# A change to a kernel

A Trainium2 kernel in raw Bass. Each change is traced through the code before it is run; then its result is given, and at the end why.

## The inputs

From the reference program:

~~~python
D_MODEL = 1024
BATCH = 1
SEQ = 256
DEPTH = 2
N_MIXERS = 2
N_A_LAYERS = (DEPTH + N_MIXERS - 1) // N_MIXERS
N_B_LAYERS = DEPTH // N_MIXERS
ATTN_HEAD_DIM = 128
ATTN_HEADS = D_MODEL // ATTN_HEAD_DIM
MOBA_BLOCK = 256
MOBA_TOPK = 3
Q_CHUNK = 128
ROPE_THETA = 10000.0
SSM_EXPAND = 2
SSM_D_INNER = SSM_EXPAND * D_MODEL
SSM_HEAD_DIM = 64
SSM_HEADS = SSM_D_INNER // SSM_HEAD_DIM
SSM_GROUPS = 8
SSM_HEADS_PER_GROUP = SSM_HEADS // SSM_GROUPS
SSM_STATE = 128
SSM_CONV = 4
SSM_CHUNK = 128
SSM_CONV_DIM = SSM_D_INNER + 2 * SSM_GROUPS * SSM_STATE
SSM_IN_DIM = SSM_D_INNER + SSM_CONV_DIM + SSM_HEADS
D_FF = 2816
EPS = 1e-6
DEPTH_2 = 1
HG_HEADS = 8
HG_DK = 128
HG_DV = D_MODEL // HG_HEADS
HG_CHUNK = 64
RET_HEADS = 8
RET_DV = D_MODEL // RET_HEADS
RET_DK = RET_DV // 2
RET_CHUNK = 128
ROPE_BASE = 10000.0
HG_Q = HG_HEADS * HG_DK
HG_V = HG_HEADS * HG_DV
RET_Q = RET_HEADS * RET_DK
RET_V = RET_HEADS * RET_DV
D_IN = sum(SPLITS)
_drawn_inputs = setup_inputs
def setup_inputs(seed=0):
    out = dict(first_inputs(seed))
    for name, value in second_inputs(seed + 1).items():
        if name != "x":
            out[name + "_2"] = value
    return out
def setup_inputs(seed=0):
    import zlib
    import numpy as np
    out = dict(_drawn_inputs(seed))
    spreads = {}
    factors = {'attn_q_norm': 4.641,
     'attn_k_norm': 5.414,
     'ssm_conv_b': 3.041,
     'norm_g_2': 6.492,
     'b_ada_2': 6.115,
     'hg_lb_logits_2': 8.0,
     'hg_norm_g_2': 8.0,
     'ret_norm_g_2': 8.0}
    for name, (base, spread) in spreads.items():
        noise = np.random.default_rng([zlib.crc32(name.encode()), seed]).standard_normal(out[name].shape)
        drawn = base * np.exp(spread * noise) if base else spread * noise
        out[name] = __import__('jax').numpy.asarray(drawn.astype(out[name].dtype))
    for name, factor in factors.items():
        out[name] = (out[name] * factor).astype(out[name].dtype)
    return out
~~~

## The kernel

This version passes the check below. Parts that the changes do not touch are left out, as marked.

~~~python
from contextlib import ExitStack
import numpy as np
import concourse.bass as bass
from concourse import mybir
F32 = mybir.dt.float32
R32 = mybir.dt.float32r
I32 = mybir.dt.int32
U32 = mybir.dt.uint32
ALU = mybir.AluOpType
ACT = mybir.ActivationFunctionType
X_AXIS = mybir.AxisListType.X
P = 128
SEQ = 256
TT = SEQ // P
D = 1024
# ... lines 16 to 19 left out
EPS = 1e-6
# ... lines 21 to 35 left out
HG_C = 64
LEVELS = 6
RH = 8
RDK = 64
RHALF = RDK // 2
SLOTS = 3
# ... lines 42 to 49 left out
def first_constants():
    i = np.arange(P)
    ident = np.eye(P)
# ... lines 53 to 63 left out
def second_constants():
# ... lines 65 to 81 left out
    keep = np.broadcast_to((np.arange(SEQ) % HG_C != 0) * 1.0, (P, SEQ))
# ... lines 83 to 99 left out
FIRST_UNIT, UNITS = {}, 0
for _name, _n in STAGES:
    FIRST_UNIT[_name] = UNITS
# ... lines 103 to 105 left out
def build(nc, w, out):
    with ExitStack() as ctx:
        sems = {}
        def sem(name):
            if name not in sems:
                sems[name] = ctx.enter_context(nc.semaphore(name))
            return sems[name]
        counts = {}
        def in_order(engine, name):
            def order(*instructions):
                for i in instructions:
                    i.then_inc(sem(name), 1)
                counts[name] = counts.get(name, 0) + len(instructions)
                engine.wait_ge(sem(name), counts[name])
# ... lines 120 to 126 left out
        def keep(name, shape, dt=F32):
            t, top[0] = at(top[0], name, shape, dt)
            return t
# ... lines 130 to 135 left out
        x = keep("x", [P, TT, D])
        hT_hi = keep("hT_hi", [P, KD, SEQ], R32)
        hT_lo = keep("hT_lo", [P, KD, SEQ], R32)
        raw = keep("raw", [P, SLOTS, UNIT])
        w_hi = keep("w_hi", [P, SLOTS, UNIT], R32)
        w_lo = keep("w_lo", [P, SLOTS, UNIT], R32)
        ffn_tiles = top[0]
        silu_g = keep("silu_g", [P, TT, FC])
        hid = keep("hid", [P, TT, FC])
        last_hidT_hi, _ = at(ffn_tiles, "last_hidT_hi", [P, 2, SEQ], R32)
        last_hidT_lo, _ = at(ffn_tiles + 4 * TT * FC, "last_hidT_lo", [P, 2, SEQ], R32)
        hidT_hi = keep("hidT_hi", [P, 2, SEQ], R32)
        hidT_lo = keep("hidT_lo", [P, 2, SEQ], R32)
# ... lines 149 to 155 stand in the diff
        gate2 = keep("gate2", [P, D])
        mod_cols = keep("mod_cols", [P, 16])
        gain2 = keep("gain2", [P, KD])
        silu_c = keep("silu_c", [P, KD])
        table_use = keep("table_use", [P, 1])
        WORK = top[0]
        psum = ctx.enter_context(nc.psum_tensor("psum", [P, 8, 512], F32))
# ... lines 163 to 165 left out
        ident, ones = c1("ident"), c1("ones")
# ... lines 167 to 178 left out
        xn = norm("xn", [P, TT, D])
# ... lines 180 to 244 left out
        ada = zoned("sum", "ada", [P, 3 * D], offset=12 * D)
# ... lines 246 to 257 left out
        out_a = zoned("key", "out_a", [P, TT, D])
# ... lines 259 to 272 left out
        scaled = zoned("key", "scaled", [P, TT, D])
        const2 = r("const2", [P, SECOND_W])
        rot = r("rot", [P, 3, RH, RHALF])
        gain_row = r("gain_row", [P, D])
# ... lines 277 to 297 left out
        def split_hi(act, unit, step=0, per=0):
            if unit >= UNITS:
                return
            n, slot, turn = place(unit, step, per)
            act.wait_ge(sem(f"landed_{slot}"), 16 * PARTS * (turn + 1))
            if unit >= SLOTS:
                act.wait_ge(sem("unit_used"), n - (SLOTS - 1))
            act.activation(w_hi[:, slot, :], raw[:, slot, :], ACT.Copy).then_inc(sem("hi_ready"), 1)
# ... lines 306 to 327 left out
        def pair_banks(c):
            b = 2 * (c % 2)
            return (b, b + 1)
        def linear_unit(pe, unit, k0, tiles, a_hi, a_lo, banks, ready=None):
            hi, lo = use_unit(pe, unit)
            for kk in range(4):
# ... lines 334 to 336 left out
                for t in range(TT):
# ... lines 338 to 341 left out
                    m = pe.matmul(to, b, hi[:, kk, :], start=False, stop=k == tiles - 1)
            m.then_inc(sem("unit_used"), 1)
        def linear_chunk(pe, unit, k0s, a_hi, a_lo, banks, ready=None):
            for j, k0 in enumerate(k0s):
                linear_unit(pe, unit + j, k0, k0s[-1] + 4, a_hi, a_lo, banks, ready)
        def turned_chunk(pe, unit, banks, ready=None, between=None):
            for j in range(2):
                hi, lo = use_unit(pe, unit + j)
                for kk in range(4):
                    k = 4 * j + kk
                    if ready:
                        pe.wait_ge(sem(ready[0]), ready[1] + k + 1)
                    for c in range(4):
                        to = psum[:, banks[c // 2], (c % 2) * SEQ:(c % 2 + 1) * SEQ]
                        a, b = hi[:, kk, c * P:(c + 1) * P], lo[:, kk, c * P:(c + 1) * P]
                        pe.matmul(to, a, hT_hi[:, k, :], start=k == 0 and c % 2 == 0, stop=False, skip_group_check=True)
                        pe.matmul(to, a, hT_lo[:, k, :], start=False, stop=False, skip_group_check=True)
                        m = pe.matmul(to, b, hT_hi[:, k, :], start=False, stop=k == KD - 1, skip_group_check=True)
                m.then_inc(sem("unit_used"), 1)
# ... lines 361 to 366 left out
        def squares(act, n):
            for h in range(2):
                for t in range(TT):
                    if n:
                        act.wait_ge(sem("x_added"), 4 * (n - 1) + 2 * h + t + 1)
# ... lines 372 to 378 stand in the diff
            if not deferred:
                squares(act, n)
                act.wait_ge(sem("rstd"), n + 1)
                for cs in HALVES:
                    act.activation(xn[:, 1, cs], x[:, 1, cs], ACT.Copy, scale=rstd[:, 1:2]).then_inc(sem("xn_1"), 1)
            if gain:
                hT_hi_tiles(act, n, gain, range(KD))
            if deferred:
                squares(act, n)
            split_hi(act, late_unit)
        def hT_hi_tiles(act, n, gain, ks):
            for k in ks:
                act.wait_ge(sem("xT"), KD * n + (k | 1) + 1)
                act.activation(hT_hi[:, k, :], turned_x(n, k), ACT.Copy, scale=col(gain[0], gain[1] + k))\
                   .then_inc(sem("hT_hi"), 1)
        def hT_lo_tiles(dve, n, gain, ks):
            for k in ks:
                dve.wait_ge(sem("hT_hi"), KD * n + (k | 1) + 1)
                dve.scalar_tensor_tensor(hT_lo[:, k, :], turned_x(n, k), col(gain[0], gain[1] + k),
# ... lines 398 to 406 stand in the diff
            if not deferred:
                dve.wait_ge(sem("rstd"), n + 1)
                for cs in HALVES:
                    dve.tensor_scalar(xn[:, 0, cs], x[:, 0, cs], rstd[:, 0:1], None, ALU.mult).then_inc(sem("xn_0"), 1)
# ... lines 411 to 419 left out
        def norm_pe(pe, n, deferred, xn_before=0):
            for k in range(KD):
                for t in range(TT):
                    if k % 4 == 0:
                        if not deferred:
                            pe.wait_ge(sem(f"xn_{t}"), xn_before + k // 4 + 1)
                        elif n:
                            pe.wait_ge(sem("x_added"), 4 * (n - 1) + 2 * (k // 4) + t + 1)
                        else:
                            pe.wait_ge(sem("x_in"), 16 * TT)
                    m = pe.transpose(psum[:, turned_x_bank(n, k), (k % 2) * SEQ + t * P:(k % 2) * SEQ + (t + 1) * P],
                                     (x if deferred else xn)[:, t, k * P:(k + 1) * P], ident)
# ... lines 432 to 466 left out
        def ffn_pe(pe, f, n, before_last=None):
            u0 = FIRST_UNIT[f]
            def gate_up(u, c, step=0, per=0, first=False, banks=GU_BANKS):
                for h in range(2):
                    if u + h:
                        hi, lo = use_unit(pe, u + h, step, per)
                    else:
                        hi, lo = (part[:, 0, :].rearrange("p (k n) -> p k n", k=4) for part in (w_hi, w_lo))
                    if h == 0 and not first and banks == GU_BANKS:
                        pe.wait_ge(sem("ffn_hid"), TT * (NFC * FFNS.index(f) + c))
                    for kk in range(4):
                        k = 4 * h + kk
                        if u + h == 0 and kk < 3:
                            pe.wait_ge(sem("first_lo"), kk + 1)
# ... lines 481 to 490 left out
                    m.then_inc(sem("unit_used"), 1)
                    if h == 0 and banks == SECOND_GU_BANKS:
                        turn(0)
            def down(u, c, step=0, per=0, first=False, last=False, ks=(0, 1)):
# ... lines 495 to 497 left out
                hi = w_hi[:, slot, :].rearrange("p (k n) -> p k n", k=2)
                lo = w_lo[:, slot, :].rearrange("p (k n) -> p k n", k=2)
                if last:
                    for h in range(2):
                        cs = slice(512 * h, 512 * h + 512)
                        for t in range(TT):
# ... lines 504 to 509 left out
                            m.then_inc(sem("unit_used" if h and t else "down_part"), 1)
# ... lines 511 to 522 left out
                if k == 1:
                    m.then_inc(sem("unit_used"), 1)
# ... lines 525 to 546 left out
        def ffn_act(act, f, n):
            u0 = FIRST_UNIT[f]
            def gate(u, c, step=0, per=0, first=False, banks=GU_BANKS):
                act.wait_ge(sem("unit_used"), place(u, step, per)[0] + 1)
# ... lines 551 to 581 left out
        def ffn_dve(dve, f, before_last=None):
# ... lines 583 to 590 left out
            def turned(c, hi=hidT_hi, lo=hidT_lo):
                dve.wait_ge(sem("ffn_hidT_hi"), NFC * FFNS.index(f) + c + 1)
                dve.tensor_tensor(lo[:, :, :], psum[:, 2, :].rearrange("p (k n) -> p k n", k=2),
                                  hi[:, :, :].bitcast(F32), ALU.subtract).then_inc(sem("ffn_hidT"), 1)
# ... lines 595 to 615 left out
            for h in range(2):
                cs = slice(512 * h, 512 * h + 512)
                for t in range(TT):
                    if h and t:
                        dve.wait_ge(sem("unit_used"), u0 + 3 * NFC)
                    else:
                        dve.wait_ge(sem("down_part"), 3 * FFNS.index(f) + 2 * h + t + 1)
                    dve.scalar_tensor_tensor(x[:, t, cs], psum[:, 4 + 2 * t + h, :], 0.5, x[:, t, cs],
                                             ALU.mult, ALU.add).then_inc(sem("x_added"), 1)
# ... lines 625 to 667 left out
        def ada_pool(pool):
# ... lines 669 to 687 left out
            pool.tensor_tensor(ada[0:1, :], ada[0:1, :], b_ada[:, :], ALU.add).then_inc(sem("ada"), 1)
# ... lines 689 to 691 left out
        def start_pe(pe):
# ... lines 693 to 697 left out
            pe.transpose(psum[:, 5, 0:n], rows_in[0:n, :], ident[0:n, 0:n]).then_inc(sem("rows_turned"), 1)
            norm_pe(pe, 0, True)
            keep_busy(pe, BUSY_AFTER_X)
        def other_vectors_pe(pe):
# ... lines 702 to 704 left out
            pe.transpose(psum[:, 3, P:2 * P], taps_in[:, :], ident).then_inc(sem("rows_turned"), 1)
# ... lines 706 to 759 left out
        def rope_tables_dve(dve):
            dve.wait_ge(sem("trig"), 1)
            sin, cos = trig[:, 0, :, :], trig[:, 1, :, :]
            for g, name in enumerate(("q", "k")):
                for part, half, table, sign, h in (("cos", 0, cos, 1.0, 0), ("cos", 1, cos, 1.0, 1),
                                                   ("sin", 0, sin, -1.0, 1), ("sin", 1, sin, 1.0, 0)):
                    gain = gains[:, g:g + 1, h * HALF:(h + 1) * HALF].broadcast_to([P, TT, HALF])
                    dve.scalar_tensor_tensor(rope_c[name, part][:, :, half, :], table, sign, gain, ALU.mult, ALU.mult)\
                       .then_inc(sem("rope_tables"), 1)
        def gate2_pe(pe):
            pe.wait_ge(sem("ada"), 1)
            for h in range(2):
                m = pe.matmul(psum[:, h, :], ones, ada[:, 2 * D + 512 * h:2 * D + 512 * (h + 1)],
                              start=True, stop=True)
            m.then_inc(sem("mod_ready"), 1)
        def gate2_dve(dve):
# ... lines 776 to 784 stand in the diff
            dve.tensor_copy(mod_cols[:, :], psum[:, 3, 0:2 * KD]).then_inc(sem("mod_read"), 1)
            dve.wait_ge(sem("mod_read"), 2)
            dve.scalar_tensor_tensor(gain2[:, :], mod_cols[:, KD:2 * KD], 1.0, col("norm_g_2", 0, KD),
# ... lines 788 to 790 left out
        QKV_COLUMNS = (0, D, 512, D + 512, 2 * D, 2 * D + 512)
# ... lines 792 to 798 left out
        def attn_sp(sp):
            u = FIRST_UNIT["qkv"]
            for c, n0 in enumerate(QKV_COLUMNS):
# ... lines 802 to 805 left out
        def load_by_rows(sp, stage, name):
            u = FIRST_UNIT[stage]
            for j, (k0, n) in enumerate(BY_ROWS):
                load_unit(sp, u + j, [(raw_unit((u + j) % SLOTS)[:, k:k + 2, :], src)
                                      for k, src in halves_of(name, k0, 512 * n)])
        def attn_pe(pe):
# ... lines 812 to 822 left out
            def wo_tile(j, k):
                n = BY_ROWS[j][1]
                hi, lo = use_unit(pe, u + j)
# ... lines 826 to 832 left out
                if k % 4 == 3:
                    m.then_inc(sem("unit_used"), 1)
# ... lines 835 to 877 left out
        def attn_act(act):
# ... lines 879 to 881 left out
            for i in range(12):
# ... lines 883 to 885 left out
                if i % 2:
                    act.wait_ge(sem("unit_used"), u + i + 1)
# ... lines 888 to 892 left out
                    if c < ROPED:
# ... lines 894 to 896 left out
                        act.activation(qk_sq[:, :, :], to, ACT.Square).then_inc(sem("qk_sq"), 1)
# ... lines 898 to 910 left out
        def head_slot_act(act, slot):
# ... lines 912 to 929 left out
            if h is not None:
# ... lines 931 to 933 left out
                for t in range(TT):
                    act.activation(prob[:, h % 2, SEEN[t]], psum[:, 5, SEEN[t]], ACT.Exp,
                                   bias=bias_s[:, h, t:t + 1], scale=q_scale(h)[:, t:t + 1],
                                   accum_out=sum_s[:, h, t:t + 1]).then_inc(sem("exps"), 1)
# ... lines 938 to 954 left out
        def attn_dve(dve):
# ... lines 956 to 975 left out
            for h in range(2):
                dve.wait_ge(sem("unit_used"), u + 3 + h)
# ... lines 978 to 1015 left out
        def prob_dve(dve, slot):
            order = in_order(dve, "vector_order")
            h = head_in(slot, 3)
            if h is not None:
                dve.wait_ge(sem("oT_hi"), h + 1)
                to, hi = (o[h // 4][:, h % 4, :] for o in (oT_lo, oT_hi))
                dve.tensor_tensor(to, psum[:, 7, 0:SEQ], hi.bitcast(F32), ALU.subtract).then_inc(sem("oT"), 1)
# ... lines 1023 to 1029 left out
        def add_to_x(dve, stage, units, banks):
            u = FIRST_UNIT[stage]
            for h in range(2):
                for j in range(units - 1):
                    split_lo(dve, u + units * h + j + SLOTS)
                dve.wait_ge(sem("unit_used"), u + units * (h + 1))
# ... lines 1036 to 1038 left out
        def add_half(dve, h, banks):
            cs = slice(512 * h, 512 * h + 512)
            for t in range(TT):
                dve.tensor_tensor(x[:, t, cs], psum[:, banks[t], :], x[:, t, cs], ALU.add).then_inc(sem("x_added"), 1)
# ... lines 1043 to 1069 left out
        def ssm_pe(pe):
            keep_busy(pe, BUSY_BEFORE_XN)
            norm_pe(pe, 4, False)
            def step_sizes():
# ... lines 1074 to 1081 left out
                m.then_inc(sem("unit_used"), 1)
# ... lines 1083 to 1108 left out
            def z_unit(j):
# ... lines 1110 to 1114 left out
                hi, lo = use_unit(pe, FIRST_UNIT["ssm_z"] + j)
# ... lines 1116 to 1122 left out
                m.then_inc(sem("unit_used"), 1)
# ... lines 1124 to 1132 left out
            def outputs(i):
# ... lines 1134 to 1138 left out
                parts = ([(cross[:, g % 2, :, :], 0)] if t else []) + [(cum(i), t)]
                for hh in range(HPG):
                    for n, (weights, rows) in enumerate(parts):
                        for half in range(2):
                            ts = slice(64 * half, 64 * half + 64)
# ... lines 1144 to 1191 left out
        def ssm_act(act):
# ... lines 1193 to 1211 left out
            for c in range(CHUNKS):
                if c == DT_CHUNK:
                    act.wait_ge(sem("unit_used"), FIRST_UNIT["ssm_dt"] + 1)
# ... lines 1215 to 1226 left out
                act.wait_ge(sem("unit_used"), u + 2)
# ... lines 1228 to 1257 left out
            def group_squares(q):
                act.wait_ge(sem("y_gated"), q + 1)
                for t in range(TT):
                    for g in (2 * q, 2 * q + 1):
                        cs = slice(GW * g, GW * (g + 1))
                        act.activation(z[:, t, cs], y[:, t, cs], ACT.Square, accum_out=y_ss[:, t, g:g + 1])\
                           .then_inc(sem("y_ss"), 1)
            def group_scale(q):
                act.wait_ge(sem("y_rstd"), q + 1)
                for t in range(TT):
                    for g in (2 * q, 2 * q + 1):
                        cs = slice(GW * g, GW * (g + 1))
                        act.activation(y[:, t, cs], y[:, t, cs], ACT.Copy, scale=y_rstd[:, t, g:g + 1])\
                           .then_inc(sem("y_scaled"), 1)
# ... lines 1272 to 1275 left out
            def turned_y(q):
                for k in range(4 * q, 4 * q + 4):
                    act.wait_ge(sem("y_turned"), (k | 1) + 1)
                    act.activation(yT_hi[:, k, :], y_bank(k), ACT.Copy, scale=col("ssm_norm", k))\
                       .then_inc(sem("yT_hi"), 1)
            for j in range(ITEMS // 2 + 1):
                q = j // 2
                if j < ITEMS // 2 and j % 2:
                    act.wait_ge(sem("unit_used"), FIRST_UNIT["ssm_z"] + j + 1)
                    act.activation(z[:, :, 512 * q:512 * (q + 1)], psum[:, 0:TT, :], ACT.Copy).then_inc(sem("z"), 1)
                if j < ITEMS // 2:
                    split_hi(act, FIRST_UNIT["ssm_z"] + j + SLOTS)
# ... lines 1288 to 1298 left out
                if j in (5, 6):
                    group_squares(j - 5)
                if j == 7:
                    group_scale(0)
# ... lines 1303 to 1316 stand in the diff
        def y_bank(k):
            b = 2 + 2 * (k // 4 % 2) + k % 4 // 2
            return psum[:, b, (k % 2) * SEQ:(k % 2 + 1) * SEQ]
        def ssm_pool(pool):
# ... lines 1321 to 1332 left out
            def group_rstd(q):
                gs = slice(2 * q, 2 * q + 2)
                pool.wait_ge(sem("y_ss"), 4 * (q + 1))
                order(pool.tensor_scalar(y_ms[:, :, gs], y_ss[:, :, gs], 1.0 / GW, EPS, ALU.mult, ALU.add))
# ... lines 1337 to 1362 left out
        def ssm_dve(dve):
# ... lines 1364 to 1444 left out
            def lo_of_y(q):
                for k in range(4 * q, 4 * q + 4):
                    dve.wait_ge(sem("yT_hi"), (k | 1) + 1)
                    dve.scalar_tensor_tensor(yT_lo[:, k, :], y_bank(k), col("ssm_norm", k),
                                             yT_hi[:, k, :].bitcast(F32), ALU.mult, ALU.subtract)\
                       .then_inc(sem("yT"), 1)
# ... lines 1451 to 1462 left out
            for j in range(ITEMS // 2 + 1):
# ... lines 1464 to 1468 left out
                if j:
                    finish(2 * j - 2)
                    if j == ITEMS // 2:
                        dve.wait_ge(sem("ssm_out"), ITEMS)
                        lo_of_y(0)
# ... lines 1474 to 1478 left out
                        split_lo(dve, FIRST_UNIT["ssm_z"] + SLOTS)
                else:
                    split_lo(dve, FIRST_UNIT["ssm_z"] + j - 1 + SLOTS)
# ... lines 1482 to 1490 stand in the diff
            for j in range(2, 6):
                split_lo(dve, u + j + SLOTS)
            dve.wait_ge(sem("unit_used"), u + 6)
            add_half(dve, 0, OUT_BANKS[0])
            split_lo(dve, u + 6 + SLOTS)
            dve.wait_ge(sem("unit_used"), u + 8)
# ... lines 1497 to 1501 left out
        NT = len(TURNED)
        TICKS = 2 * (len(CHUNKS2) - NT)
        STEPS = 2 * (LEVELS + 1)
        K_ROWS, STATES_12, STATE_3, OUT_A, RET_TURN, RET_SCORES, RET_STATE, OUT_B = range(STEPS + 3, STEPS + 11)
        def second_sp(sp):
            u = FIRST_UNIT["in2"]
            for c, n0 in enumerate(CHUNKS2):
# ... lines 1509 to 1512 left out
            load_by_rows(sp, "out2", "w_out_2")
            for t in range(TT):
                sp.wait_ge(sem(f"final_{t}"), 2)
                sp.dma_start(out[0, t * P:(t + 1) * P, :], xn[:, t, :]).then_inc(sem("stored"), 16)
            sp.wait_ge(sem("stored"), 16 * TT)
        def second_pe(pe):
            mod_pe(pe)
# ... lines 1520 to 1525 stand in the diff
                turned_chunk(pe, u + 2 * c, pair_banks(c), ("hT", KD * 6) if c == 0 else None)
            for i in range(TICKS):
                c, j = NT + i // 2, i % 2
                if j == 0:
                    pe.wait_ge(sem("in2_out"), c - 1)
# ... lines 1531 to 1536 stand in the diff
                        pe.matmul(to, a, hi[:, kk, :], start=k == 0, stop=False)
                        pe.matmul(to, a, lo[:, kk, :], start=False, stop=False)
# ... lines 1539 to 1566 stand in the diff
            level = i // 2 - 1
            if i % 2 == 0 and 0 <= level <= LEVELS:
                pe.wait_ge(sem("hg_pair" if level else "hg_k"), 4 * level if level else 2)
                if level >= 2:
                    pe.wait_ge(sem("hg_att"), 2 * (level - 1))
                a, b = (hg_pair, hg_pair) if level else (hg_k, hg_q)
                for h in range(HEADS):
                    half, hh = divmod(h, 4)
                    for t in range(TT):
                        at_ = (hh * TT + t) * HG_C
                        for c in range(2):
                            cs = slice(t * P + c * HG_C, t * P + (c + 1) * HG_C)
                            m = pe.matmul(psum[c * HG_C:(c + 1) * HG_C, level_bank(level, half), at_:at_ + HG_C],
# ... lines 1580 to 1582 left out
            if i == K_ROWS:
                pe.wait_ge(sem("hg_decayed"), 2)
                pe.wait_ge(sem("hg_att"), STEPS)
                for n in range(HEADS * TT):
                    h, t = divmod(n, TT)
                    m = pe.transpose(psum[:, 4 + n // 4, n % 4 * P:(n % 4 + 1) * P],
                                     hg_k[:, h, t * P:(t + 1) * P], ident)
# ... lines 1590 to 1602 left out
            if i == OUT_A:
                pe.wait_ge(sem("hg_decayed"), 1)
                def from_state(c, h):
                    rows = slice(c % 2 * HG_C, (c % 2 + 1) * HG_C)
                    bank = psum[rows, 4 + 2 * (c // 2) + h // 4, h % 4 * P:(h % 4 + 1) * P]
# ... lines 1608 to 1624 left out
            if i == RET_TURN:
                pe.wait_ge(sem("out_a"), TT)
# ... lines 1627 to 1633 left out
            if i == RET_SCORES:
                pe.wait_ge(sem("ret_T"), 4)
                for n in range(RH * TT):
                    j, odd, t = n // 4, n // 2 % 2, n % 2
                    rows, ts = slice(odd * RDK, (odd + 1) * RDK), slice(t * P, (t + 1) * P)
                    at_ = j % 2 * SEQ + t * P
                    m = pe.matmul(psum[:, 4 + 2 * odd + j // 2, at_:at_ + P], ret_T[rows, j, 1, ts],
                                  ret_T[rows, j, 0, ts], start=True, stop=True)
# ... lines 1642 to 1650 left out
            if i == OUT_B:
                pe.wait_ge(sem("ret_state"), 1)
                pe.wait_ge(sem("ret_q_cross"), 1)
                for t in range(TT):
                    for h in range(RH):
                        bank = psum[:, 4 + 2 * t + h % 2, h // 2 * P:(h // 2 + 1) * P]
                        m = pe.matmul(bank, ret_att[:, h * TT + t, :], ret_v[:, t, h * P:(h + 1) * P],
                                      start=h < 2, stop=t == 0, skip_group_check=True)
                    for h in range(RH if t else 0):
                        rows = slice(h % 2 * RDK, (h % 2 + 1) * RDK)
                        bank = psum[:, 4 + 2 * t + h % 2, h // 2 * P:(h // 2 + 1) * P]
                        m = pe.matmul(bank, ret_q_cross[rows, h // 2, :], ret_state[rows, h // 2, :],
                                      start=False, stop=True, skip_group_check=True)
                    m.then_inc(sem("out_b_ready"), 1)
        def second_loads(act):
            act.dma_start(const2[:, :], w["second_constants"]).then_inc(sem("const2_in"), 16)
            act.dma_start(gain_row[:, :], w["hg_norm_g_2"][0].partition_broadcast(P)).then_inc(sem("gain_a_in"), 16)
# ... lines 1668 to 1674 stand in the diff
                act.activation(h_tmp[:, k, :], turned_x(6, k), ACT.Identity, bias=mod_cols[:, k:k + 1],
                               scale=gain2[:, k:k + 1]).then_inc(sem("h_act"), 1)
            def hi_of_h(k):
                act.wait_ge(sem("h_act" if k & 2 else "h_dve"), 2 * (k // 4) + k % 2 + 1)
                act.activation(hT_hi[:, k, :], h_tmp[:, k, :], ACT.Copy).then_inc(sem("hT_hi"), 1)
            for k in (0, 4):
                hi_of_h(k)
                modulated(k + 2)
                hi_of_h(k + 1)
# ... lines 1684 to 1689 stand in the diff
            def leave(c):
                act.wait_ge(sem("unit_used"), u + 2 * c + 2)
                n0, b = CHUNKS2[c], pair_banks(c)[0]
                src = psum[:, b:b + 2, :]
                cs = slice(n0 % D, n0 % D + 512)
# ... lines 1695 to 1710 left out
                else:
                    n = 2 * (n0 >= GB) + (n0 % D) // 512
# ... lines 1713 to 1715 left out
            for c in range(NT):
                split_hi(act, u + 2 * c + SLOTS)
                leave(c)
                split_hi(act, u + 2 * c + 1 + SLOTS)
            for half in range(2):
                act.wait_ge(sem("hg_f"), 4 * half + 4)
                act.wait_ge(sem("hg_k"), half + 1)
                hs = slice(4 * half, 4 * half + 4)
                act.activation(hg_b[:, hs, :], hg_b[:, hs, :], ACT.Ln).then_inc(sem("hg_log"), 1)
            def hi_of_m(half):
                for k in range(4 * half, 4 * half + 4):
                    act.wait_ge(sem("m_turned"), (k | 1) + 1)
                    act.activation(mT_hi[:, k, :], psum[:, 4 + k // 2, (k % 2) * SEQ:(k % 2 + 1) * SEQ], ACT.Copy)\
                       .then_inc(sem("mT_hi"), 1)
            for i in range(TICKS):
                second_act_tick(act, i)
                if i == TICKS - 1:
                    hi_of_m(0)
                    leave(NT + i // 2)
                split_hi(act, u + 2 * NT + i + SLOTS)
                if i % 2 and i < TICKS - 1:
# ... lines 1737 to 1743 stand in the diff
                act.activation(xn[:, t, 0:512], scaled[:, t, 0:512], ACT.Copy, scale=rstd[:, t:t + 1])\
                   .then_inc(sem(f"final_{t}"), 1)
        def second_act_tick(act, i):
# ... lines 1747 to 1769 left out
            if i == OUT_A + 1:
                for t in range(TT):
                    act.wait_ge(sem("out_a_ready"), t + 1)
                    act.activation(out_a[:, t, :].rearrange("p (b n) -> p b n", b=2), psum[:, 4 + 2 * t:6 + 2 * t, :],
                                   ACT.Copy).then_inc(sem("out_a"), 1)
                for t in range(TT):
                    act.wait_ge(sem("out_a"), TT)
                    act.activation(square_a[:, t, :], out_a[:, t, :], ACT.Square).then_inc(sem("square_a"), 1)
# ... lines 1778 to 1786 left out
            if i == OUT_B + 1:
# ... lines 1788 to 1793 left out
                for t in range(TT):
                    act.wait_ge(sem("out_b"), TT)
                    act.activation(square_b[:, t, :], out_b[:, t, :], ACT.Square).then_inc(sem("square_b"), 1)
        def second_pool(pool):
# ... lines 1798 to 1800 left out
            for s in range(2, STEPS):
                level, half = divmod(s, 2)
# ... lines 1803 to 1806 left out
                pool.wait_ge(sem("hg_b"), 4 * half + 4)
# ... lines 1808 to 1832 left out
            for h in range(2):
                cs = slice(512 * h, 512 * (h + 1))
                pool.wait_ge(sem("gated"), h + 1)
                pool.tensor_tensor(gate_a[:, :, cs], gate_a[:, :, cs], across_tokens(gain_row[:, cs]), ALU.mult)\
# ... lines 1837 to 1846 left out
            pool.dma_start(gain_row[:, :], w["ret_norm_g_2"][0].partition_broadcast(P)).then_inc(sem("gain_in"), 16)
            pool.wait_ge(sem("gain_in"), 16)
            pool.wait_ge(sem("in2_out"), NT + 12)
            for h in range(2):
                cs = slice(512 * h, 512 * (h + 1))
                pool.tensor_tensor(gate_b[:, :, cs], gate_b[:, :, cs], across_tokens(gain_row[:, cs]), ALU.mult)\
                    .then_inc(sem("gained"), 1)
            head_rstd_pool(pool, 1)
            pool.wait_ge(sem("gained"), 4)
            pool.dma_start(gain_row[:, :], w["final_g_2"][0].partition_broadcast(P)).then_inc(sem("gain_in"), 16)
# ... lines 1857 to 1865 stand in the diff
        def head_rstd_pool(pool, a):
            pool.wait_ge(sem("head_ss"), TT * (a + 1))
            order = in_order(pool, "gpsimd_order")
            order(pool.tensor_scalar(head_ms[:, a, :], head_ss[:, a, :], 1.0 / HD, EPS, ALU.mult, ALU.add))
            pool.tensor_tensor(head_rstd[:, a, :], head_ms[:, a, :], neg_half[:, 0:TT * HEADS], ALU.pow)\
                .then_inc(sem("head_rstd"), 1)
        def second_dve(dve):
# ... lines 1873 to 1875 left out
            for n, l in enumerate((l0, l1)):
# ... lines 1877 to 1901 left out
            for c in range(NT):
                split_lo(dve, u + 2 * c + SLOTS)
                split_lo(dve, u + 2 * c + 1 + SLOTS)
                if c >= 2:
                    half = c - 2
                    dve.wait_ge(sem("in2_out"), c + 1)
                    for h in range(4 * half, 4 * half + 4):
                        dve.tensor_scalar(hg_b[:, h, :], hg_k[:, h, :], lb_rest[:, h:h + 1], lb[:, h:h + 1],
                                          ALU.mult, ALU.add).then_inc(sem("hg_f"), 1)
                    dve.wait_ge(sem("hg_f"), 4 * half + 4)
                    hs = slice(4 * half, 4 * half + 4)
# ... lines 1913 to 1916 left out
            for half in range(2):
                dve.wait_ge(sem("hg_log"), half + 1)
                for h in range(4 * half, 4 * half + 4):
                    dve.tensor_tensor_scan(hg_b[:, h, :], c2("keep"), hg_b[:, h, :], 0.0, ALU.mult, ALU.add)\
                       .then_inc(sem("hg_b"), 1)
            for i in range(TICKS):
                if i < TICKS - 2:
# ... lines 1924 to 1931 stand in the diff
                    gate(dve, c)
                if i == TICKS - 3:
                    normed(dve, 1, out_b, None, (0,))
# ... lines 1935 to 1955 stand in the diff
                                         ALU.mult, ALU.mult).then_inc(sem(f"final_{t}"), 1)
        def second_dve_lo(dve, k):
            dve.wait_ge(sem("hT_hi"), 6 * KD + k + 1)
            dve.tensor_tensor(hT_lo[:, k, :], h_tmp[:, k, :], hT_hi[:, k, :].bitcast(F32), ALU.subtract)\
               .then_inc(sem("hT"), 1)
        def gate(dve, c):
            n = 2 * (CHUNKS2[c] >= GB) + CHUNKS2[c] % D // 512
# ... lines 1963 to 1967 left out
        def lo_of_m(dve, half):
            for k in range(4 * half, 4 * half + 4):
                dve.wait_ge(sem("mT_hi"), (k | 1) + 1)
                dve.tensor_tensor(mT_lo[:, k, :], psum[:, 4 + k // 2, (k % 2) * SEQ:(k % 2 + 1) * SEQ],
                                  mT_hi[:, k, :].bitcast(F32), ALU.subtract).then_inc(sem("mT"), 1)
        def mix(dve, c, half):
            cs = slice(512 * half, 512 * (half + 1))
            gate(dve, c)
            order = in_order(dve, "vector_order")
            dve.wait_ge(sem("gated"), 3 + half)
            b = out_b[:, :, cs]
            order(dve.tensor_tensor(b, b, gate_b[:, :, cs], ALU.mult))
            dve.tensor_tensor(out_a[:, :, cs], out_a[:, :, cs], b, ALU.add).then_inc(sem("m"), 1)
# ... lines 1981 to 1997 left out
        def second_dve_tick(dve, i):
            for s in (i - 1, i) if i % 2 and 1 <= i // 2 <= LEVELS else ():
                level, half = divmod(s, 2)
# ... lines 2001 to 2139 left out
~~~

## The check

Each version is built for the chip and then run in the instruction-level simulator with its race detector on. The run must end, and the outputs must be finite and agree with the reference within bounds. A version can fail by a data race, a semaphore race, a deadlock, NaN or inf, wrong values, a read of memory that it has not written, or a refusal by the build. The simulator fills memory that was never written with NaN and refuses most reads of bytes that still belong to an earlier tile.

## Change 1, to the kernel above

~~~diff
--- before.py
+++ after.py
@@ -149,7 +149,7 @@
         const1 = keep("const1", [P, FIRST_W])
         cols = keep("cols", [P, P])
         taps = keep("taps", [P, P])
-        sumsq = keep("sumsq", [P, 2, TT])
+        sumsq = keep("sumsq", [P, 3, TT])
         meansq = keep("meansq", [P, TT])
         rstd = keep("rstd", [P, TT])
         neg_half = keep("neg_half", [P, 2 * SH])
@@ -372,7 +372,7 @@
                     else:
                         act.wait_ge(sem("x_in"), 16 * TT)
                     cs = slice(512 * h, 512 * (h + 1))
-                    act.activation(xn[:, t, cs], x[:, t, cs], ACT.Square, accum_out=sumsq[:, h, t:t + 1])\
+                    act.activation(xn[:, t, cs], x[:, t, cs], ACT.Square, scale=D ** -0.5, accum_out=sumsq[:, h, t:t + 1])\
                        .then_inc(sem("sumsq"), 1)
         HALVES = (slice(0, D // 2), slice(D // 2, D))
         def norm_act(act, n, gain, deferred, late_unit=UNITS):
@@ -398,9 +398,10 @@
                                          hT_hi[:, k, :].bitcast(F32), ALU.mult, ALU.subtract).then_inc(sem("hT"), 1)
         def norm_pool(pool, n):
             order = in_order(pool, "gpsimd_order")
+            pool.wait_ge(sem("sumsq"), 4 * n + 2)
+            order(pool.tensor_scalar(meansq[:, :], sumsq[:, 0, :], 1.0, EPS, ALU.mult, ALU.add))
             pool.wait_ge(sem("sumsq"), 4 * (n + 1))
-            order(pool.tensor_tensor(meansq[:, :], sumsq[:, 0, :], sumsq[:, 1, :], ALU.add))
-            order(pool.tensor_scalar(meansq[:, :], meansq[:, :], 1.0 / D, EPS, ALU.mult, ALU.add))
+            order(pool.tensor_tensor(meansq[:, :], meansq[:, :], sumsq[:, 1, :], ALU.add))
             pool.tensor_tensor(rstd[:, :], meansq[:, :], neg_half[:, 0:TT], ALU.pow).then_inc(sem("rstd"), 1)
         def norm_dve(dve, n, gain, deferred, units=()):
             early, late = units[:-1], units[-1:]
@@ -776,9 +777,11 @@
             dve.wait_ge(sem("mod_ready"), 1)
             dve.tensor_copy(gate2[:, :].rearrange("p (a n) -> p a n", a=2), psum[:, 0:2, :])\
                .then_inc(sem("mod_read"), 1)
+        MOD_WIDTH = 64
         def mod_pe(pe):
             for j in range(2 * KD):
-                m = pe.matmul(psum[:, 3, j:j + 1], ada[:, j * P:(j + 1) * P], ones[:, 0:1], start=True, stop=True)
+                m = pe.matmul(psum[:, 3, j:j + MOD_WIDTH], ada[:, j * P:(j + 1) * P], ones[:, 0:MOD_WIDTH],
+                              start=True, stop=True)
             m.then_inc(sem("mod_ready"), 1)
         def mod_dve(dve):
             dve.wait_ge(sem("mod_ready"), 2)
@@ -1303,14 +1306,14 @@
                     group_scale(1)
             u = FIRST_UNIT["ssm_out"] + SLOTS
             turned_y(1)
+            group_squares(2)
             split_hi(act, u)
-            group_squares(2)
+            group_scale(2)
+            group_squares(3)
             split_hi(act, u + 1)
-            group_scale(2)
             turned_y(2)
-            group_squares(3)
+            group_scale(3)
             split_hi(act, u + 2)
-            group_scale(3)
             turned_y(3)
             for j in range(3, 7):
                 split_hi(act, u + j)
@@ -1482,9 +1485,9 @@
                 if j in (4, 5):
                     gate_y(j - 4)
             gate_y(2)
+            lo_of_y(1)
             gate_y(3)
             u = FIRST_UNIT["ssm_out"]
-            lo_of_y(1)
             for q in (2, 3):
                 split_lo(dve, u + q - 2 + SLOTS)
                 lo_of_y(q)
@@ -1520,6 +1523,13 @@
             pe.wait_ge(sem("mod_read"), 1)
             norm_pe(pe, 6, False, TT)
             u = FIRST_UNIT["in2"]
+            def turn_m(half):
+                pe.wait_ge(sem("m"), half + 1)
+                for k in range(4 * half, 4 * half + 4):
+                    for t in range(TT):
+                        a = (k % 2) * SEQ + t * P
+                        m = pe.transpose(psum[:, 4 + k // 2, a:a + P], out_a[:, t, k * P:(k + 1) * P], ident)
+                    m.then_inc(sem("m_turned"), 1)
             for c in range(NT):
                 if c >= 2:
                     pe.wait_ge(sem("in2_out"), c - 1)
@@ -1531,6 +1541,8 @@
                 hi, lo = use_unit(pe, u + 2 * NT + i)
                 for kk in range(4):
                     k = 4 * j + kk
+                    if i == TICKS - 1 and kk == 3:
+                        turn_m(0)
                     for t in range(TT):
                         to = psum[:, pair_banks(c)[t], :]
                         a, b = hT_hi[:, k, t * P:(t + 1) * P], hT_lo[:, k, t * P:(t + 1) * P]
@@ -1539,28 +1551,25 @@
                         m = pe.matmul(to, b, hi[:, kk, :], start=False, stop=k == KD - 1)
                 m.then_inc(sem("unit_used"), 1)
                 second_pe_tick(pe, i)
-            def turn_m(half):
-                pe.wait_ge(sem("m"), half + 1)
-                for k in range(4 * half, 4 * half + 4):
-                    for t in range(TT):
-                        a = (k % 2) * SEQ + t * P
-                        m = pe.transpose(psum[:, 4 + k // 2, a:a + P], out_a[:, t, k * P:(k + 1) * P], ident)
-                    m.then_inc(sem("m_turned"), 1)
             u = FIRST_UNIT["out2"]
             for n in range(2):
-                turn_m(n)
+                if n:
+                    turn_m(n)
                 pe.wait_ge(sem("in2_out"), len(CHUNKS2) - 1 + n)
                 linear_unit(pe, u + n, 0, KD, mT_hi, mT_lo, pair_banks(n), ("mT", 0))
             linear_unit(pe, u + 2, 4, KD, mT_hi, mT_lo, pair_banks(0), ("mT", 0))
             hi, lo = use_unit(pe, u + 3)
-            for t in range(TT):
-                to = psum[:, pair_banks(1)[t], :]
+            parts = [(0, 0, 512), (1, 0, 256), (1, 256, 512)]
+            for n, (t, c0, c1_) in enumerate(parts):
+                to = psum[:, pair_banks(1)[t], c0:c1_]
                 for kk in range(4):
                     a, b = mT_hi[:, 4 + kk, t * P:(t + 1) * P], mT_lo[:, 4 + kk, t * P:(t + 1) * P]
-                    pe.matmul(to, a, hi[:, kk, :], start=False, stop=False)
-                    pe.matmul(to, a, lo[:, kk, :], start=False, stop=False)
-                    m = pe.matmul(to, b, hi[:, kk, :], start=False, stop=kk == 3)
-                m.then_inc(sem("unit_used" if t else "out_part"), 1)
+                    pe.matmul(to, a, hi[:, kk, c0:c1_], start=False, stop=False, skip_group_check=t > 0)
+                    pe.matmul(to, a, lo[:, kk, c0:c1_], start=False, stop=False, skip_group_check=t > 0)
+                    m = pe.matmul(to, b, hi[:, kk, c0:c1_], start=False, stop=kk == 3,
+                                  skip_group_check=t > 0)
+                m.then_inc(sem("out_part" if n < 2 else "unit_used"), 1)
+        LAST_PARTS = [(0, 0, 0, 512), (0, 1, 0, 512), (1, 0, 512, 1024), (1, 1, 512, 768), (2, 1, 768, 1024)]
         def level_bank(level, half):
             return 4 + 2 * half + level % 2
         def second_pe_tick(pe, i):
@@ -1668,7 +1677,7 @@
         def blocks_of(ap, size):
             return ap.rearrange("p h (n b) -> p (h n) b", b=size)
         def second_act(act):
-            norm_act(act, 6, None, False, FIRST_UNIT["in2"] - 1 + SLOTS)
+            norm_act(act, 6, None, False)
             act.wait_ge(sem("gain2"), 1)
             def modulated(k):
                 act.wait_ge(sem("xT"), 6 * KD + (k | 1) + 1)
@@ -1684,6 +1693,7 @@
                 modulated(k + 3)
                 hi_of_h(k + 2)
                 hi_of_h(k + 3)
+            split_hi(act, FIRST_UNIT["in2"] - 1 + SLOTS)
             act.wait_ge(sem("lb_diff"), 2)
             act.activation(lb_e[:, :, :], lb_e[:, :, :], ACT.Exp).then_inc(sem("lb_e"), 1)
             u = FIRST_UNIT["in2"]
@@ -1737,7 +1747,10 @@
                     leave(NT + i // 2)
             hi_of_m(1)
             split_hi(act, FIRST_UNIT["out2"] + SLOTS)
-            squares(act, 7)
+            for n, (row, t, a, b) in enumerate(LAST_PARTS):
+                act.wait_ge(sem("x_added"), 4 * 6 + n + 1)
+                act.activation(xn[:, t, a:b], x[:, t, a:b], ACT.Square, scale=D ** -0.5,
+                               accum_out=sumsq[:, row, t:t + 1]).then_inc(sem("sumsq"), 1)
             act.wait_ge(sem("gained_x"), TT)
             for t in range(TT):
                 act.wait_ge(sem("rstd"), 8 + t)
@@ -1857,9 +1870,13 @@
             order = in_order(pool, "gpsimd_order")
             for t in range(TT):
                 ts = slice(t, t + 1)
+                pool.wait_ge(sem("sumsq"), 4 * 7 + t + 1)
+                order(pool.tensor_scalar(meansq[:, ts], sumsq[:, 0, ts], 1.0, EPS, ALU.mult, ALU.add))
                 pool.wait_ge(sem("sumsq"), 4 * 7 + 2 + t + 1)
-                order(pool.tensor_tensor(meansq[:, ts], sumsq[:, 0, ts], sumsq[:, 1, ts], ALU.add))
-                order(pool.tensor_scalar(meansq[:, ts], meansq[:, ts], 1.0 / D, EPS, ALU.mult, ALU.add))
+                order(pool.tensor_tensor(meansq[:, ts], meansq[:, ts], sumsq[:, 1, ts], ALU.add))
+                if t:
+                    pool.wait_ge(sem("sumsq"), 4 * 7 + 5)
+                    order(pool.tensor_tensor(meansq[:, ts], meansq[:, ts], sumsq[:, 2, ts], ALU.add))
                 pool.tensor_tensor(rstd[:, ts], meansq[:, ts], neg_half[:, ts], ALU.pow).then_inc(sem("rstd"), 1)
         def across_tokens(row):
             return row.unsqueeze(1).broadcast_to([P, TT, row.shape[1]])
@@ -1924,8 +1941,8 @@
                     second_dve_tick(dve, i)
                 c = NT + i // 2
                 if i == TICKS - 1:
+                    lo_of_m(dve, 0)
                     normed(dve, 1, out_b, None, (1,))
-                    lo_of_m(dve, 0)
                     mix(dve, c, 1)
                 split_lo(dve, u + 2 * NT + i + SLOTS)
                 if i % 2 and GA <= CHUNKS2[c] < GB:
@@ -1935,21 +1952,22 @@
                     mix(dve, c, 0)
             lo_of_m(dve, 1)
             split_lo(dve, FIRST_UNIT["out2"] + SLOTS)
-            for h in range(2):
-                cs = slice(512 * h, 512 * (h + 1))
-                for t in range(TT):
-                    if h and not t:
-                        dve.wait_ge(sem("out_part"), 1)
-                    else:
-                        dve.wait_ge(sem("unit_used"), FIRST_UNIT["out2"] + h + 3)
-                    order(dve.tensor_tensor(scaled[:, t, cs], psum[:, 2 * h + t, :], gate2[:, cs], ALU.mult))
-                    dve.tensor_tensor(x[:, t, cs], scaled[:, t, cs], x[:, t, cs], ALU.add).then_inc(sem("x_added"), 1)
-                if h == 0:
+            for n, (row, t, a, b) in enumerate(LAST_PARTS):
+                bank = 2 * (n >= 2) + t
+                if n in (2, 3):
+                    dve.wait_ge(sem("out_part"), n - 1)
+                else:
+                    dve.wait_ge(sem("unit_used"), FIRST_UNIT["out2"] + (4 if n == 4 else 3))
+                order(dve.tensor_tensor(scaled[:, t, a:b], psum[:, bank, a % 512:a % 512 + b - a], gate2[:, a:b], ALU.mult))
+                dve.tensor_tensor(x[:, t, a:b], scaled[:, t, a:b], x[:, t, a:b], ALU.add).then_inc(sem("x_added"), 1)
+                if n == 1:
                     dve.wait_ge(sem("gain_in"), 32)
                     dve.wait_ge(sem("x_added"), 4 * 6 + 2)
                     for t in range(TT):
-                        dve.tensor_tensor(scaled[:, t, cs], x[:, t, cs], gain_row[:, cs], ALU.mult)\
+                        dve.tensor_tensor(scaled[:, t, 0:512], x[:, t, 0:512], gain_row[:, 0:512], ALU.mult)\
                            .then_inc(sem("gained_x"), 1)
+            dve.wait_ge(sem("x_added"), 4 * 6 + len(LAST_PARTS))
+            cs = slice(512, 1024)
             for t in range(TT):
                 dve.wait_ge(sem("rstd"), 8 + t)
                 dve.scalar_tensor_tensor(xn[:, t, cs], x[:, t, cs], rstd[:, t:t + 1], gain_row[:, cs],
~~~

### Trace

1. The diff, hunk by hunk.
 - `sumsq` grows to `[P, 3, TT]`, 8 bytes per partition more.
 - `squares` takes `scale=D ** -0.5`.
 - `norm_pool` starts at `sumsq` 4n+2 and builds `meansq` in two ops.
 - `mod_pe` writes 64 columns per matmul in bank 3.
 - `ssm_act` and `ssm_dve` are reordered (`y`, `z`, `yT_hi`, `yT_lo`; semaphores `y_ss`, `yT_hi`, `unit_used`).
 - `turn_m(0)` moves into the last input unit (banks 4 and 5, `m`, `m_turned`).
 - The last output unit is issued in three parts (banks 2 and 3, `out_part`, `unit_used`).
 - One `split_hi` in `second_act` moves behind the `hi_of_h` calls.
 - Final squares, rstd and residual add follow `LAST_PARTS`.
 - `lo_of_m(dve, 0)` moves before `normed`.

2. Scale. ACTIVATE applies scale before the function, so the accumulator holds the sum of (x/32)², which is sum/1024. `norm_pool` no longer multiplies by `1.0 / D` but by 1.0, then adds EPS once and row 1. The value is right. `squares` runs h=0 t=0, h=0 t=1 first, so at 4n+2 both columns of row 0 exist. `order(...)` separates the write of `meansq` from its next read. This closes.

3. `mod_pe`. Trip j=0 writes columns 0:64, j=7 writes 7:71, j=15 writes 15:79. Does a later trip spoil column j? Trip j' starts at column j' > j, so column j is last written by trip j. Each has `start=True`, hence overwrites. `ones` serves as a 128-column stationary operand in `gate2_pe`, so 0:64 exists. The copy reads only `psum[:, 3, 0:2 * KD]`. The values close; the readers of columns 16:79 from the preceding stage are in left-out lines.

4. ssm reorder. ACT now runs turned_y(1), squares(2), split u, scale(2), squares(3), split u+1, turned_y(2), scale(3), split u+2, turned_y(3). Can it block? squares(2) needs `y_gated` 3, from `gate_y(2)`, which on DVE precedes `lo_of_y(1)`. squares(3) needs `gate_y(3)`, behind `lo_of_y(1)`, which needs `yT_hi` 8 from turned_y(1), already issued. scale(2) needs `y_rstd` 3, whose Pool wait is `y_ss` 12, met by squares(2). The unit waits of `split_hi` keep their order, and turned_y(2) still follows the split of u+1. No cycle is visible; PE's side is left out.

5. `turn_m(0)` inside tick TICKS-1 at kk=3. It waits `m` 1. DVE increments that at i = TICKS-3 in `mix(dve, c, 0)`, which needs `leave` of that chunk, covered by PE ticks up to TICKS-3. No cycle. Transposes go to `4 + k // 2` for k=0..3, banks 4 and 5. The open sums are in `pair_banks(c)`, among banks 0 to 3. `m` 1 follows normed `out_b`, so the earlier contents have left. Could `mT_hi`, if it shares bytes with `hT_hi`, be overwritten too soon? hi_of_m(0) writes tiles 0..3, while PE has only tile k=7 left to read. The last `leave` waits for the whole unit before hi_of_m(1). DVE's `lo_of_m(dve, 0)` needs only `mT_hi` 4, which ACT gives before `leave`; then gate and mix(1) follow. Closed.

6. The moved `split_hi(act, FIRST_UNIT["in2"] - 1 + SLOTS)` splits unit in2+2. ACT now first waits `gain2` and `h_dve`, both from DVE. Does DVE wait for this unit's `hi_ready` before giving them? The DVE loop shown starts at in2+3, so the lo split of in2+2 sits in left-out lines. If it stood before `mod_dve`, this would deadlock. The printed lines do not decide.

7. Counts of the last parts. `x_added` starts at 24; DVE's five adds take it to 29, and ACT waits 25..29. `sumsq` goes 29 (row 0, t0), 30 (row 0, t1), 31 (row 1, t0), 32 (row 1, t1), 33 (row 2, t1). Pool waits 29 and 31 for t=0, and 30, 32, 33 for t=1. All match. DVE waits: n=0,1 for `unit_used` out2+3; n=2 for `out_part` 1; n=3 for `out_part` 2; n=4 for out2+4. Columns: 512%512 gives 0:256 and 768%512 gives 256:512. DVE's wait for 29 orders its own x writes before the final reads. The final `xn` writes follow the squares through `rstd`. The indices close.

8. Banks of the last parts. `parts` gives (0, 0, 512) in bank 2, then (1, 0, 256) and (1, 256, 512), both in `psum[:, pair_banks(1)[1], ...]`, bank 3. After kk=3 of part 1, PE increments `out_part` to 2. It then goes straight into part 2: twelve matmuls to bank 3, columns 256:512, with no wait between. DVE for n=3 has `bank = 2 * (n >= 2) + t` = 3 and waits only `out_part` 2. It then runs `tensor_tensor(scaled[:, 1, 512:768], psum[:, 3, 0:256], ...)`. Both touch all 128 partitions, therefore all four quadrants.

9. Is there something that orders them? DVE's read waits for part 1 only, and nothing tells PE that the read is done. The bytes are disjoint, 0:256 against 256:512. The Trainium skill's PSUM page states that a TensorE write and a VectorE read on one bank × quadrant collide even at disjoint columns, so the guard has to be per bank. The columns do not close it. The old code gave t=1 one increment, after its whole bank, and DVE read bank 3 only then. Other reads here keep the same discipline: `(k | 1) + 1` waits for both halves of a bank. If DVE is late from n=2, the two might miss each other in time, but no semaphore makes that so.

10. Accumulation in the halves. Unit u+1 set the bits over all 512 columns with `start=True` at k=0, and both halves use `start=False`, so sums continue. `skip_group_check=t > 0` covers the split group. Values are right apart from the collision.

11. Weighing. The fault supported by printed lines is step 8: DVE reads bank 3 while PE is free to write its other half, with no ordering either way. The deadlock of step 6 would come earlier in the run but rests on lines not printed. The forecast is a PSUM bank conflict between the DVE read of part n=3 and PE's third part.

Verdict before the run: it fails with a data race (chance of passing: 14 in 100).

### Result

The version failed with a data race.

~~~text
PsumBankConflict: PSUM bank conflict (core 0): DVE READ(psum) and the earlier PE WRITE(psum) both use PSUM bank 3, partitions 0-31, and nothing orders them: the earlier instruction is PE instruction #7004 and engine DVE is only synchronized with PE instructions through #6992.
Prior Instruction I-9607 :  PE Matmult out=[dt.float32@psum_set+1792:[[4096, 128], [1, 256]]] in=[dt.float32r@w_hi_53_set+3840:[[6144, 128], [1, 256]], dt.float32r@mT_lo_164_set+1920:[[2048, 128], [1, 128]]] start_tensor_calc=False stop_tensor_calc=True tile_size=(128, 128) tile_position=(0, 0)  update:S[unit_used]++1
Current Instruction I-4014 : DVE TensorTensor wait:S[out_part]>=2 out=[dt.float32@scaled_165_set+1536:[[2048, 128], [1, 256]]] in=[dt.float32@psum_set+1536:[[4096, 128], [1, 256]], dt.float32@gate2_68_set+512:[[1024, 128], [1, 256]]] op=AluOpType.mult  update:S[vector_order]++1
~~~

## Trying a fix

Step 8 found this. Bank 3 starts at 1536: DVE reads 1536:1792 on `out_part` 2, which is PE #6992. #7004, twelve matmuls later, is the last of part 2 and writes from 1792. The read has to wait for the whole bank, through `unit_used`; part n=2 reads bank 2 and may keep its wait.

~~~diff
--- before.py
+++ after.py
@@ -1955,8 +1955,8 @@
             for n, (row, t, a, b) in enumerate(LAST_PARTS):
                 bank = 2 * (n >= 2) + t
-                if n in (2, 3):
-                    dve.wait_ge(sem("out_part"), n - 1)
+                if n == 2:
+                    dve.wait_ge(sem("out_part"), 1)
                 else:
-                    dve.wait_ge(sem("unit_used"), FIRST_UNIT["out2"] + (4 if n == 4 else 3))
+                    dve.wait_ge(sem("unit_used"), FIRST_UNIT["out2"] + (4 if n > 2 else 3))
                 order(dve.tensor_tensor(scaled[:, t, a:b], psum[:, bank, a % 512:a % 512 + b - a], gate2[:, a:b], ALU.mult))
                 dve.tensor_tensor(x[:, t, a:b], scaled[:, t, a:b], x[:, t, a:b], ALU.add).then_inc(sem("x_added"), 1)
~~~

Part n=3 now reads bank 3 after PE's last matmul, whose increment brings `unit_used` to out2+4, so no write to the bank is left. PE waits for nothing new, so no cycle arises. `out_part` 2 stays without a waiter, but it follows the counted increment on PE. The counts of `x_added`, `sumsq` and `rstd` are unchanged. The remaining risk is a fault in the final squares or stores, or wrong values, that the early stop hid. Chance of passing: 88 in 100.

The patched version stopped with an error in the simulator.

~~~text
RuntimeError: Attempt to read from psum tensor psum but that data is in the middle of an accumulation group. 
~~~

### A second try, on top of the first

The first try's cause was right and the bank conflict is gone; another fault that it hid now shows. The message is short and names no instruction, bank or columns. By the printed lines it is likely bank 3: `linear_unit` for out2+1 opens that group with `start=k == 0` over all 512 columns and without `skip_group_check`. The change then gives `stop=kk == 3` only in two 256-column parts, both under `skip_group_check=t > 0`. No checked matmul over the opened 512 columns ends the group, so it likely still counts as open when DVE reads. `turned_chunk` and `OUT_B` skip the check from their first matmul on. A repair must end the group over the same columns and with the check on. As DVE now waits for the whole bank, t=1 can go back to full width; `LAST_PARTS` keeps the narrower adds and squares.

~~~diff
--- before.py
+++ after.py
@@ -1560,14 +1560,12 @@
             linear_unit(pe, u + 2, 4, KD, mT_hi, mT_lo, pair_banks(0), ("mT", 0))
             hi, lo = use_unit(pe, u + 3)
-            parts = [(0, 0, 512), (1, 0, 256), (1, 256, 512)]
-            for n, (t, c0, c1_) in enumerate(parts):
-                to = psum[:, pair_banks(1)[t], c0:c1_]
+            for t in range(TT):
+                to = psum[:, pair_banks(1)[t], :]
                 for kk in range(4):
                     a, b = mT_hi[:, 4 + kk, t * P:(t + 1) * P], mT_lo[:, 4 + kk, t * P:(t + 1) * P]
-                    pe.matmul(to, a, hi[:, kk, c0:c1_], start=False, stop=False, skip_group_check=t > 0)
-                    pe.matmul(to, a, lo[:, kk, c0:c1_], start=False, stop=False, skip_group_check=t > 0)
-                    m = pe.matmul(to, b, hi[:, kk, c0:c1_], start=False, stop=kk == 3,
-                                  skip_group_check=t > 0)
-                m.then_inc(sem("out_part" if n < 2 else "unit_used"), 1)
+                    pe.matmul(to, a, hi[:, kk, :], start=False, stop=False)
+                    pe.matmul(to, a, lo[:, kk, :], start=False, stop=False)
+                    m = pe.matmul(to, b, hi[:, kk, :], start=False, stop=kk == 3)
+                m.then_inc(sem("unit_used" if t else "out_part"), 1)
         LAST_PARTS = [(0, 0, 0, 512), (0, 1, 0, 512), (1, 0, 512, 1024), (1, 1, 512, 768), (2, 1, 768, 1024)]
         def level_bank(level, half):
~~~

Both banks of the last unit now end their groups over the 512 columns that out2+1 opened, with the check on, as in the version that passed. `out_part` reaches 1, which is all that DVE waits for, and `unit_used` still gains one for this unit. DVE reads bank 3 in two pieces after the stop. If the message meant another group, it stays. The final squares and stores are also still untried. Chance of passing: 86 in 100.

The patched version passed the check.

The last run confirms that waiting for all of bank 3, with the t=1 group ended at full width, passes; the patched version was not run on a chip. The first try's wait cures the bank conflict. The second try leaves every sum as it was and only satisfies the simulator's group check. Together they give up PE's column split and DVE's early read of 512:768. The second try's `start=k == 0` for `linear_unit` rests on left-out lines: the matmul printed there has `start=False`. Its "must end the group over the same columns and with the check on" is too strict: `turned_chunk` turns the check off from its first matmul on, and its sums are read in the version that passes. No run tested restored width alone.

## Why change 1 failed

The rule that decides the first fault, on the Trainium skill's PSUM page, goes by bank and 32-partition quadrant, not by address. Before the change, t=1 had one increment, on `unit_used`, after its whole bank, and DVE waited for it.

The second fault is of the simulator's group check: a read is refused while its data is in the middle of an accumulation group. The runs bear out that the narrow parts, which turn the check off with `skip_group_check=t > 0`, did not end the group that out2+1 left open. The message names no bank, and no run separates the narrower columns from the check turned off. Its matmuls stop at `k == tiles - 1`, with `tiles` = KD, which k = 0 to 3 never reaches. The same page states that `last_mm` has no observable effect on hardware, so this refusal shows no wrong sum.

A chip is exposed too: the PSUM page gives `PSUM_COLLISION`, status 1004 and mostly wrong read data when the accesses overlap in time. Not run here.

The trace in hindsight. Steps 8 and 9 decided it and hold: bank 3 for both sides, `out_part` 2 before twelve more matmuls, and the per-bank rule applied despite disjoint columns. Step 10 found the sums right but took `skip_group_check=t > 0` to cover the split group; the second run refused a read in the middle of a group. It also took `start=True` at k=0 from `linear_unit` lines that are left out. Steps 3, 4 and 6 left doubts on unprinted lines: readers of bank 3 columns 16:79, PE's side of the ssm reorder, and a deadlock from the moved `split_hi`. The patched version keeps all three edits and passes, so none fails the check. The early `turn_m(0)` and the scaled squares of steps 5 and 2 are kept as well, and so is `LAST_PARTS` of step 7.

To carry over. When a matmul output is split into column parts so that another engine can read the first part early, compute the PSUM bank of each part. If the parts share a bank and quadrant, the reader's wait must cover the last write to that bank, or the reader and the remaining writes must be ordered some other way. For the simulator's group check, see also that a group opened with the check on is ended in a way that the check follows before it is read; here, ending it at full width with the check on passed.
